# A change to a kernel

A Trainium2 kernel in raw Bass. Each change is traced through the code before it is run; then its result is given, and at the end why.

## The inputs

From the reference program:

~~~python
D_MODEL = 1024
BATCH = 1
SEQ = 128
DEPTH = 2
DEC_BATCH = 1
DEC_SEQ = 256
PAST_LEN = 128
GRID_W = 64
EPS = 1e-6
N_MOD = 6
POOL_GROUPS = 4
POOL_WINDOWS = (2, 4, 8, 16)
POOL_DIM = D_MODEL // 2
POOL_GROUP_DIM = POOL_DIM // POOL_GROUPS
ATT_HEADS = 4
ATT_QK_DIM = 64
ATT_V_DIM = 2 * ATT_QK_DIM
ATT_QK_TOTAL = ATT_HEADS * 2 * ATT_QK_DIM
ATT_DIM = ATT_HEADS * ATT_V_DIM
ROPE_BASE = 10000.0
Q_BLOCK = 128
SSD_DIM = D_MODEL // 2
SSD_HEAD_DIM = 64
SSD_HEADS = SSD_DIM // SSD_HEAD_DIM
SSD_GROUPS = 2
SSD_STATE = 128
SSD_CONV_W = 3
SSD_CHUNK = 128
SSD_XBC_DIM = SSD_DIM + 2 * SSD_GROUPS * SSD_STATE
MIX_DIM = POOL_DIM + ATT_DIM + SSD_DIM
IN_SIZES = (POOL_DIM, ATT_QK_TOTAL, ATT_QK_TOTAL, ATT_DIM, SSD_DIM, SSD_XBC_DIM, 2 * SSD_HEADS)
IN_DIM = sum(IN_SIZES)
FFN_DIM = ((8 * D_MODEL // 3 + 127) // 128) * 128
FFN_CONV_W = 3
kernel_name = 'hybrid_flow_prefix_trunk'
~~~

The reference program's inputs, by name, type and shape:

~~~text
x_prompt: float32 [1, 128, 1024]
x_sample: float32 [1, 256, 1024]
c: float32 [1, 1024]
cache_attn_k: float32 [1, 2, 128, 4, 2, 64]
cache_attn_v: float32 [1, 2, 128, 4, 128]
state_ssd: float32 [1, 2, 2, 8, 64, 128]
c_ctx: float32 [1024]
w_mod: float32 [2, 1024, 6144]
b_mod: float32 [2, 6144]
norm1_g: float32 [2, 1024]
w_in: float32 [2, 1024, 3600]
pool_w: float32 [2, 4, 128, 128]
pool_scale: float32 [2, 512]
att_lambda: float32 [2, 4, 64]
att_subln_g: float32 [2, 128]
ssd_conv_w: float32 [2, 3, 1024]
ssd_conv_b: float32 [2, 1024]
ssd_dt_bias: float32 [2, 2, 8]
ssd_A_log: float32 [2, 2, 8]
ssd_D: float32 [2, 8]
ssd_norm_g: float32 [2, 512]
w_gate: float32 [2, 1024, 3072]
b_gate: float32 [2, 3072]
w_branch: float32 [2, 1536, 1024]
w_out: float32 [2, 1024, 1024]
norm2_g: float32 [2, 1024]
ffn_w_up: float32 [2, 1024, 5632]
ffn_conv_w: float32 [2, 3, 5632]
ffn_conv_b: float32 [2, 5632]
ffn_w_down: float32 [2, 2816, 1024]
final_norm_g: float32 [1024]
~~~

## The kernel

This version passes the check below. Parts that the changes do not touch are left out, as marked.

~~~python
from contextlib import ExitStack
import numpy as np
import concourse.bass as bass
from concourse import mybir
F32 = mybir.dt.float32
F32R = mybir.dt.float32r
ALU = mybir.AluOpType
ACT = mybir.ActivationFunctionType
AX = mybir.AxisListType
P = 128
D = 1024
KT = D // P
DEPTH = 2
SEQ, LAT, PAST = 128, 256, 128
GRID_W = 64
EPS = 1e-6
CTX0 = LAT
T = CTX0 + SEQ
SEGS = ((0, LAT), (CTX0, T))
# ... lines 20 to 28 left out
ULAT, UCTX = PADL, PADL + LAT + 2 * PADL
# ... lines 30 to 95 left out
    kind, j, part = UNITS[u]
    if kind == VV:
        return [G_OF[(VV, c)] for c in range(NCH)] if part == 3 else []
    if kind == BRANCH:
        return [G_OF[(BRANCH, j)], G_OF[(BRANCH, j + 1)]]
    if kind == DOWN:
        return [G_OF[(DOWN, j)]] if part == 2 else []
    return [G_OF[(kind, j)]]
def head_slots(p):
    return [j for j in (2 * p, 2 * p + 1)] + [KT + j for j in (2 * p, 2 * p + 1) if j in PE_SCALE]
def mod_places():
    order = [*range(3 * KT), *range(4 * KT, MOD_G2), *range(3 * KT, 4 * KT), *range(MOD_G2, MODT)]
    tiles = [(l, m) for l in range(DEPTH) for m in order][MOD_HEAD:]
    units = []
    for l in range(DEPTH):
        units += [(l, u) for u in FRONT if u not in ROTATED] + [(l, u) for u in (*LATE, *OUT_MODS)]
        units += [(l, UP0 + 5 * i + 7) for i in range(MODT - MOD_G2)]
        if l + 1 < DEPTH:
            units += [(l, DOWN0 + i) for i in range(MOD_HEAD + 2) if i not in (8, 17)]
    return dict(zip(units, tiles, strict=True))
MOD_PLACES = mod_places()
G2_LAST = [max(u for (_l, u), t in MOD_PLACES.items() if t == (lw, MODT - 1)) for lw in range(DEPTH)]
def mod_after(l, u):
    return MOD_PLACES.get((l, u))
MODS = [(l, u) for l in range(DEPTH) for u in range(NU) if mod_after(l, u)]
MOD_NO = {lu: i for i, lu in enumerate(MODS)}
MOD_LEAD = 4
def stream_order():
    order = []
    for n in range(DEPTH * NU + MOD_LEAD):
        if n < DEPTH * NU:
            order.append((n // NU, "w", n % NU))
        l, u = divmod(n - MOD_LEAD, NU)
        if n >= MOD_LEAD and (l, u) in MOD_NO:
            order.append((l, "mod", u))
    return order
STREAM = stream_order()
NS = len(STREAM)
COLS = {}
for _u, (_k, _j, _c) in enumerate(UNITS):
    COLS[_u] = P * (DOWN_CUTS[_c][1] - DOWN_CUTS[_c][0]) if _k == DOWN else P * KT
PAR = {}
_at = 0
for _name, _n in (("n2g", KT), ("pscale", 4), ("subg", 1), ("li", 1), ("oml", 1),
                  ("cw", 24), ("cb", 8), ("ssdg", 4), ("ssdD", 4), ("bgate", 24), ("fw", 6 * FT), ("fb", 2 * FT),
                  ("dtb", 16), ("alog", 16), ("lam", 4 * QK), ("wdt", KT * 16), ("plw", 4 * P)):
    PAR[_name] = (_at, _n)
    _at += _n
NPAR = _at
NBIAS = DEPTH * (MODT + KT)
TAB = {}
_at = 0
for _name, _n in (("ident", P), ("eps", 1), ("sel", 16), ("ones", P), ("le", P), ("ge", P),
                  ("negf", P), ("negb", P), ("cos", LAT), ("sin", LAT), ("edge", 64)):
    TAB[_name] = (_at, _n)
    _at += _n
NTAB = _at
TAB_FIRST = TAB["le"][0]
TASKS = tuple((h, chunks) for h in range(HEADS) for chunks in ((0,), (1, 2)))
NATT = len(TASKS)
HALF = P // 2
VALUES = tuple([(i, TASKS[i][1][0])] + ([(i - 1, 2)] if i and i % 2 == 0 else []) + ([(i, 2)] if i == NATT - 1 else [])
               for i in range(NATT))
SCORE_AT = {NCH * (i // 2) + i % 2: i for i in range(NATT)}
TURN_AT = {NCH * (i // 2) + 1 + 2 * (i % 2): i for i in range(NATT)}
VALUE_AT = {NCH * (i // 2) + 2 + 2 * (i % 2): i for i in range(NATT)}
def last_part(i):
    return NCH * TASKS[i][0] + TASKS[i][1][-1]
NY = NCH * SSD_G
NMISC = 11
NCONV = 8 + 2 * FT
M_DT, M_DTT, M_SM, M_PW, M_SSD, M_N2 = 1, 2, 3, 4, 8, 10
S_TASKS = ((0, 0), (1, 1))
ENDS_KEEP, ENDS_WEIGH, ENDS_COPY, ENDS_OUT = BRANCH0 + 7, (OUT0, OUT0 + 1), DOWN0 + 3, DOWN0 + 6
ROTATE_SLOTS = (0, 1, 2, 3, 5, 6)
SLOT_PW, SLOT_X, SLOT_A, SLOT_S, SLOT_Y = 4, 14, 17, 17, 19
SLOT_LN = SLOT_X + 1
SLOT_WDC = 7
POOLING = (UU0 + 4, UU0 + 6, UU0 + 9, UU0 + 12)
Y_SLOTS = 2
# ... lines 176 to 181 stand in the diff
def scan_task(s, lag=0):
    y_, rest = divmod(s - lag - SLOT_Y, Y_SLOTS)
    return y_ if rest == 0 and 0 <= y_ < NY else None
CONTEXT_STEPS = tuple(SLOT_Y + Y_SLOTS * y for y in range(2 * SSD_G, NY))
def norm_number(l, nth):
    return 2 * l + nth - 1
def count(l, per, i):
    return l * per + i + 1
class Steps:
    def __init__(self, eng, sem):
        self.eng, self.sem, self.n = eng, sem, 0
    def then(self, ins):
        ins.then_inc(self.sem, 1)
        self.n += 1
        self.eng.wait_ge(self.sem, self.n)
def tables():
    t = np.zeros((P, NTAB), np.float32)
    def put(name, a):
        at, n = TAB[name]
        t[:, at:at + n] = a
    i, j = np.arange(P)[:, None], np.arange(P)[None, :]
    put("ident", i == j)
    put("ones", 1.0)
    put("le", i <= j)
    put("ge", i >= j)
    put("negf", np.where(j >= i, 0.0, NEG))
    put("negb", np.where(j <= i, 0.0, NEG))
    tok = np.arange(LAT)
    half = QK // 2
    inv = (np.float32(10000.0) ** (-np.arange(0, half, 2, dtype=np.float32) / np.float32(half))).astype(np.float32)
    ang = np.zeros((P, LAT), np.float32)
    sign = np.zeros((P, 1), np.float32)
    for p in range(P):
        d = p % QK
        pos = (tok // GRID_W if d < half else tok % GRID_W).astype(np.float32)
        ang[p] = pos * inv[d % (half // 2)]
        sign[p] = -1.0 if d % half < half // 2 else 1.0
    put("cos", np.cos(ang))
    put("sin", np.sin(ang) * sign)
    edge = np.zeros((4, 2, PADL), np.float32)
    for g, w in enumerate(WINDOWS):
        h = w // 2
        for k in range(PADL):
            edge[g, 0, k] = 1.0 / (min(k, h) + h)
            tail = PADL - k
            edge[g, 1, k] = 1.0 / (min(tail, h) + h)
    put("edge", edge.reshape(1, 64))
    put("eps", EPS)
    put("sel", np.arange(P)[:, None] % 16 == np.arange(16)[None, :])
    return t
def build(nc, wstream, whead, par, bias, tab, xs, xp, cvec, cvec_rows, kc, vc, st0, fng, y, newk, newv, news):
    ctx = ExitStack()
    with ctx:
        def sb(name, shape, dt=F32, where=ctx):
            return where.enter_context(nc.sbuf_tensor(name, shape, dt))
        def sem(name):
            return ctx.enter_context(nc.semaphore(name))
        raw = sb("raw", [P, NRAW, P * KT])
        rawm = sb("rawm", [P, NMOD, P * KT])
        wh = sb("wh", [P, NHL, P * KT], F32R)
        wl = sb("wl", [P, NHL, P * KT], F32R)
        x = sb("x", [P, KT, T])
        hh = sb("hh", [P, KT, T], F32R)
        hl = sb("hl", [P, KT, T], F32R)
        with ExitStack() as a:
            gates = sb("gates", [P, 24, T], where=a)
            xbc = sb("xbc", [P, 8, T], where=a)
            zz = sb("zz", [P, 4, T], where=a)
            ut = sb("ut", [P, 4, UW], where=a)
            ot = sb("ot", [P, HEADS, T], where=a)
        with ExitStack() as a:
            sb("under_gates", [P, 24, T], where=a)
            osh = sb("osh", [P, 4, T], F32R, where=a)
            osl = sb("osl", [P, 4, T], F32R, where=a)
        with ExitStack() as a:
            ah = sb("ah", [P, FT, T], F32R, where=a)
            al = sb("al", [P, FT, T], F32R, where=a)
        with ExitStack() as a:
            junk_front = sb("junk_front", [P, 2, D], where=a)
        with ExitStack() as a:
# ... lines 262 to 271 left out
        with ExitStack() as a:
# ... lines 273 to 275 left out
            pr = sb("pr", [P, 2, 2, PAST + LAT], where=a)
            at_ = sb("at", [P, 2 * (PAST + LAT) + P], where=a)
# ... lines 278 to 313 left out
        tb = sb("tb", [P, NTAB])
# ... lines 315 to 350 left out
        mixes = ctx.enter_context(nc.psum_tensor("mixes", [P, 3, 512], F32))
        mix5 = mixes[:, 0, :]
        mix6 = mixes[:, 1, :]
        mix7 = mixes[:, 2, :]
        dtc = gates[:, 13, :]
        head_bank = [(mix7, mix5)[p % 2][:, 8 * (p // 2):8 * (p // 2) + 8] for p in range(KT // 2)]
# ... lines 357 to 359 left out
        def score_banks(t):
            if t < 2:
                return mix5[:, 0:PAST + LAT], mix6[:, 0:PAST + LAT]
# ... lines 363 to 367 left out
        def turned(i):
            a0 = (PAST + LAT) * (i % 2)
            return at_[:, a0:a0 + P * (3 if i % 2 == 0 else 4)]
        def value_bank(t):
            return (mix5, mix7, mix6)[t][:, LAST]
# ... lines 373 to 379 left out
        def tab_(name):
            at, n = TAB[name]
            return tb[:, at:at + n]
        ident, ones, le, ge = (tab_(n) for n in ("ident", "ones", "le", "ge"))
# ... lines 384 to 540 left out
        def _(sp):
            sp.dma_start(cs[:, :], cvec).then_inc(cs_in, 16)
            sp.dma_start(bm[:, :], bias).then_inc(cs_in, 16)
            sp.dma_start(tb[:, 0:TAB_FIRST], tab[:, 0:TAB_FIRST]).then_inc(ones_in, 16)
# ... lines 545 to 548 left out
            sp.dma_start(x[:, :, 0:LAT], xs).then_inc(x_in, 16)
            sp.dma_start(x[:, :, CTX0:T], xp).then_inc(x_in, 16)
            load_head(1)
            for i, (l, kind, u) in enumerate(STREAM):
# ... lines 553 to 556 left out
                if i == JOINT + 1:
                    sp.dma_start(tb[:, TAB_FIRST:NTAB], tab[:, TAB_FIRST:NTAB]).then_inc(tab_in, 16)
# ... lines 559 to 573 left out
        def _(pool):
# ... lines 575 to 595 left out
            def clear_pads(l):
# ... lines 597 to 600 left out
                for c0, c1 in ((0, PADL), (ULAT + LAT, UCTX), (UCTX + SEQ, UW)):
# ... lines 602 to 644 left out
                    pool.dma_start(bank[:, :], row.partition_broadcast(P)).then_inc(rows_in[d], 16)
            pool.wait_ge(head_done, KT // 2)
            pool.dma_start(fg[:, :], fng).then_inc(fg_in, 16)
            for l in range(DEPTH):
                if l:
                    pool.wait_ge(mod_used, sum(lu[0] < l for lu in MODS))
                    pool.wait_ge(st_out, 32 * l)
                else:
                    pool.wait_ge(h_lo, SP_N1 + KT)
                load_cache(l)
                for u in range(NU):
                    if u == OUT0:
                        pool.wait_ge(mod_used, sum(lu < (l, OUT0) for lu in MODS))
                        pool.wait_ge(gb_done, count(l, 24, 23))
                        pool.dma_start(crow[:, :, :], cvec_rows).then_inc(crow_in, 16)
                    if u + AHEAD in POOL_LO:
                        lo(l, u + AHEAD)
                    if u == 4:
                        clear_pads(l)
                    if u in POOLING:
                        pooling(l, POOLING.index(u))
                    if u == MIX0 + 8:
                        pool.wait_ge(qk_done, count(l, 2 * HEADS, 2 * HEADS - 1))
                        pool.dma_start(newk[l], kt_[:, :, PAST + CTX0:PAST + T]).then_inc(k_out, 16)
                        pool.wait_ge(v_in, count(l, NCH, NCH - 1))
                        pool.dma_start(newv[l], vv[:, 3, :]).then_inc(v_out, 16)
                    if u == MIX0 + SLOT_RUNS:
                        put_runs(l)
                    if u - MIX0 in ROW_SLOTS:
                        load_rows(l, ROW_SLOTS.index(u - MIX0))
                    if u == MIX0 + SLOT_X:
                        pool.wait_ge(av_done, count(l, NATT, NATT - 1))
                        pool.wait_ge(k_out, 16 * (l + 1))
                        pool.wait_ge(v_out, 16 * (l + 1))
                        for d in range(2):
                            pool.dma_start(hst[:, d, :], st0[l, d]).then_inc(state_in, 16)
                    if u == ENDS_OUT:
                        for d in range(2):
                            pool.wait_ge(ends_kept, count(l, 2, d))
                            pool.dma_start(news[l, d], ends[:, d, :]).then_inc(st_out, 16)
                    if u == MIX0 + SLOT_RMS:
                        for g in range(2):
                            pool.wait_ge(zsq_done, 2 * l + g + 1)
                            nc.gpsimd.tensor_tensor(rst[:, 2 * g, :], rst[:, 2 * g, :], rst[:, 2 * g + 1, :], ALU.add) \
                                .then_inc(zsq_sum, 1)
                    if BRANCH0 + 5 <= u < BRANCH0 + 9:
                        for j in (2 * (u - BRANCH0 - 5), 2 * (u - BRANCH0 - 5) + 1):
                            pool.wait_ge(gb_done, count(l, 24, KT + j))
                            nc.gpsimd.tensor_tensor(gates[:, j, :], gates[:, j, :], gates[:, KT + j, :], ALU.add) \
                                .then_inc(mg_done, 1)
                    if u == LATE_ROWS - 2:
                        pool.wait_ge(qk_done, count(l, 2 * HEADS, 2 * HEADS - 1))
                        pool.wait_ge(op_done, count(l, 4, 3))
                        pool.dma_start(crow_late[:, :, :], cvec_rows).then_inc(crow_in, 16)
                    if u == DOWN0 + 2 and l + 1 < DEPTH:
                        pool.wait_ge(h_full, count(l, NFULL, NFULL - 1))
                        load_params(l + 1)
                    if u >= DOWN0 and UNITS[u][2] == 2:
                        if u == DOWN0 + 2:
                            pool.wait_ge(misc_done, count(l, NMISC, M_N2))
                        sum_square(UNITS[u][1], norm_number(l + 1, 0))
            pool.wait_ge(st_out, 32 * DEPTH)
            pool.wait_ge(k_out, 16 * DEPTH)
            pool.wait_ge(v_out, 16 * DEPTH)
        @block.tensor
        def _(pe):
            mm = nc.tensor.matmul
            def mean_squares(l, i):
                n = norm_number(l, i == M_N2)
                misc_turn(l, i)
                pe.wait_ge(sq_sum, POOLED_SQ * (n + 1))
                for (a0, a1), bank in zip(SEGS, SUM_BANKS):
                    mm(bank[:, a0:a1], ones, sqa[:, a0:a1], start=True, stop=False)
                pe.wait_ge(sq_done, KT + (KT - 1) * (n + 1))
                for (a0, a1), bank in zip(SEGS, SUM_BANKS):
                    mm(bank[:, a0:a1], ones, th[:, (KT - 2) % 2, a0:a1], start=False, stop=False)
                pe.wait_ge(sq_last, 2 * n + 1)
                mm(mz[:, A0:A1], ones, th[:, (KT - 1) % 2, A0:A1], start=False, stop=True).then_inc(sum_half, 1)
                pe.wait_ge(sq_last, 2 * n + 2)
                mm(mix5[:, B0:B1], ones, th[:, (KT - 1) % 2, B0:B1], start=False, stop=True).then_inc(misc_done, 1)
# ... lines 725 to 730 stand in the diff
                        last = mm(acc[2 * v + k // 4][:, P * (k % 4):P * (k % 4) + P],
                                  cpad[:, k, v:v + 1].to_broadcast([P, P]), ident, start=True, stop=True)
                    last.then_inc(rows_made, 1)
            def head_transposes(j):
                n = PE_SCALE.index(j)
                pe.wait_ge(head_in[j], 16)
                if n == 0:
                    pe.wait_ge(crow_ready, 2)
                    pe.wait_ge(rs_ready, 1)
                for half in range(2):
                    if n:
                        pe.wait_ge(wt_in, 2 * n + half - 1)
                    for i in range(4):
                        last = nc.tensor.transpose(wt_bank[half][:, P * i:P * i + P],
                                                   head[:, 2 * j + 1, P * (4 * half + i):P * (4 * half + i) + P], ident)
                    last.then_inc(wt_done, 1)
            def shift_products(j):
                p, i = divmod(j, 2)
                if p and i == 0:
                    pe.wait_ge(part_in, p)
                pe.wait_ge(head_in[j], 16)
                for k in range(KT):
                    g = k % 4
                    last = mm(mix6[32 * g:32 * g + 32, P * i:P * i + P], cpad[:, k, :], head[:, 2 * j, P * k:P * k + P],
                              start=(k < 4), stop=(k >= 4))
                return last
            def scale_products(j):
                p = j // 2
                n, at = PE_SCALE.index(j), P * head_slots(p).index(KT + j)
                for k in range(KT):
                    g = k % 4
                    if g == 0:
                        pe.wait_ge(wt_in, 2 * n + k // 4 + 1)
                    last = mm(mix6[32 * g:32 * g + 32, at:at + P], cpad[:, k, :], wt[:, n % NWT, k, :],
                              start=(k < 4), stop=(k >= 4))
                return last
            def head_sums(p):
                pe.wait_ge(part_in, p + 1)
                for i in range(len(head_slots(p))):
                    last = mm(head_bank[p][:, 2 * i:2 * i + 2], part[:, P * i:P * i + P], tab_("sel")[:, 0:2],
                              start=True, stop=True)
                last.then_inc(head_done, 1)
            def first_joint():
                def weights(i, k):
                    return wh[:, i, P * k:P * k + P], wl[:, i, P * k:P * k + P]
                def high_products(k, i):
                    w1, w2 = weights(i, k)
                    mm(acc[i][:, 0:T], w1, hh[:, k, :], start=(k == 0), stop=False)
                    mm(acc[i][:, 0:T], w2, hh[:, k, :], start=False, stop=False)
                def low_product(k, i):
                    return mm(acc[i][:, 0:T], weights(i, k)[0], hl[:, k, :], start=False, stop=(k == KT - 1))
                def tile(k, between=None):
                    if k == 0:
                        for i in range(JOINT):
                            wait_lo(pe, i)
                    pe.wait_ge(h_hi, count(0, NSPLIT, SP_N1 + k))
                    for i in range(JOINT):
                        high_products(k, i)
                    if between is not None:
                        head_sums(between)
                    pe.wait_ge(h_lo, count(0, NSPLIT, SP_N1 + k))
                    for i in range(JOINT):
                        last = low_product(k, i)
                        if i == 0 and k == KT - 3:
                            last.then_inc(joint_left, 1)
                for p in range(1, KT // 2):
                    j = 2 * p
                    if j in PE_SCALE:
                        head_transposes(j)
                        shift_products(j)
                        if p > 1:
                            tile(j - 3)
                        scale_products(j)
                        shift_products(j + 1).then_inc(part_done, 1)
                    else:
                        shift_products(j)
                        shift_products(j + 1).then_inc(part_done, 1)
                        tile(j - 3)
                    tile(j - 2, between=p)
                tile(KT - 3)
# ... lines 811 to 824 left out
            def first_squares():
                for j in range(KT):
                    pe.wait_ge(sq_done, j + 1)
                    last = mm(mz, ones, sq0[:, j, :], start=(j == 0), stop=(j == KT - 1))
# ... lines 829 to 834 left out
            def three(out, sh, sl, mhi, mlo, start, stop):
                mm(out, sh, mhi, start=start, stop=False)
                mm(out, sh, mlo, start=False, stop=False)
                return mm(out, sl, mhi, start=False, stop=stop)
            def unit(l, u):
# ... lines 840 to 881 left out
                else:
# ... lines 883 to 892 left out
                    for k in late:
                        pe.wait_ge(h_hi, count(l, NSPLIT, first + k))
                        w1, w2 = blk(k)
                        mm(bank[:, 0:T], w1, srch[:, k, :], start=False, stop=False)
                        mm(bank[:, 0:T], w2, srch[:, k, :], start=False, stop=False)
                    for k in late:
                        pe.wait_ge(h_lo, count(l, NSPLIT, first + k))
                        last = mm(bank[:, 0:T], blk(k)[0], srcl[:, k, :], start=False, stop=(k == KT - 1))
                last.then_inc(unit_used, 1)
            def joint(l, u0, split0):
# ... lines 903 to 916 left out
                for k in range(KT - 2):
                    pe.wait_ge(h_hi, count(l, NSPLIT, split0 + k))
                    for i in range(JOINT):
                        w1, w2 = weights(i, k)
                        mm(banks[i][:, 0:T], w1, hh[:, k, :], start=(k == 0), stop=False)
                        mm(banks[i][:, 0:T], w2, hh[:, k, :], start=False, stop=False)
                    pe.wait_ge(h_lo, count(l, NSPLIT, split0 + k))
                    for i in range(JOINT):
                        last = mm(banks[i][:, 0:T], weights(i, k)[0], hl[:, k, :], start=False, stop=False)
# ... lines 926 to 931 left out
                mm(banks[0][:, 0:T], w1, hh[:, KT - 1, :], start=False, stop=False)
                mm(banks[0][:, 0:T], w2, hh[:, KT - 1, :], start=False, stop=False)
                pe.wait_ge(h_lo, count(l, NSPLIT, split0 + KT - 1))
                mm(banks[0][:, 0:T], w1, hl[:, KT - 1, :], start=False, stop=True).then_inc(unit_used, 1)
# ... lines 936 to 938 left out
            def time_steps(l):
                misc_turn(l, M_DT)
                pe.wait_ge(par_ready, l + 1)
                for half, src in enumerate((hh, hl)):
                    for k in range(KT):
                        g = 32 * (k % 4)
                        last = mm(mz[g:g + 32, :], wd[:, k, :], src[:, k, :].bitcast(F32),
                                  start=(half == 0 and k < 4), stop=(half == 1 and k >= 4))
                last.then_inc(misc_done, 1)
            def time_transposes(l):
                misc_turn(l, M_DTT)
                for c in range(NCH):
                    last = mm(mz[:, 16 * c:16 * c + 16], dtc[:, CHUNK0[c]:CHUNK0[c] + P], tab_("sel"),
                              start=True, stop=True)
                last.then_inc(misc_done, 1)
            def cumulative(l):
# ... lines 955 to 958 left out
                for d in range(2):
                    mm(mz[:, n * d:n * d + n], tri[d], a3[:, :, SSD_H * d:SSD_H * d + SSD_H], start=True, stop=True)
                mm(mz[:, 2 * n:4 * n], ones, adt[:, :], start=True, stop=True)
                pe.wait_ge(ada_done, l + 1)
                for c in range(NCH):
                    for d in range(2):
                        last = mm(mz[32 * c:32 * c + 32, 2 * P:3 * P], ada[:, c, d, :], tri[d], start=(d == 0), stop=(d == 1))
                last.then_inc(misc_done, 1)
            def scores(l, i):
# ... lines 968 to 976 left out
                for t in chunks:
                    nk, k0 = (PAST + LAT, 0) if t < 2 else (SEQ, PAST + CTX0)
                    for m_, out in enumerate(score_banks(t)):
                        q = slice(QK * m_, QK * m_ + QK)
                        for n in range(2):
                            half = slice(HALF * n, HALF * n + HALF)
                            tok = slice(CHUNK0[t] + HALF * n, CHUNK0[t] + HALF * n + HALF)
                            last = mm(out[half, :], qt[q, h, tok], kt_[q, h, k0:k0 + nk], start=True, stop=True)
                last.then_inc(s_done, 1)
            def transposes(l, i):
# ... lines 987 to 991 left out
                for b in range(3):
                    last = nc.tensor.transpose(mix7[:, P * b:P * b + P], pr[:, i % 2, 0, P * b:P * b + P], ident)
                if i % 2:
                    last = nc.tensor.transpose(mix7[:, LAST], weight_tiles(i, 2)[0], ident)
                last.then_inc(tr_done, 1)
            def values(l, i):
# ... lines 998 to 1004 left out
                for n, t in VALUES[i]:
                    h = TASKS[n][0]
                    tiles = (0, 1, 2) if t < 2 else (3,)
                    for b, v in enumerate(tiles):
                        last = mm(value_bank(t), turned(n)[:, P * v:P * v + P], vv[:, v, P * h:P * h + P],
                                  start=(b == 0), stop=(b == len(tiles) - 1))
                last.then_inc(av_done, 1)
            def chunk(l, c):
# ... lines 1013 to 1018 left out
                for j in range(4):
                    nc.tensor.transpose(mix5[:, P * j:P * j + P], xbc[:, j, tok], ident)
                for g in range(2):
                    nc.tensor.transpose(mix6[:, P * g:P * g + P], xbc[:, 4 + g, tok], ident)
                for g in range(2):
                    last = mm(mix6[:, P * (2 + g):P * (3 + g)], xbc[:, 4 + g, tok], xbc[:, 6 + g, tok],
                              start=True, stop=True)
                last.then_inc(xt_done, 1)
            def chunk_state(l, k):
# ... lines 1028 to 1032 left out
                    pe.wait_ge(at_done, count(l, NATT, NATT - 1))
                for g in range(2):
                    last = mm(mix7[:, 2 * P * g:2 * P * g + 2 * P], bg[:, c, P * g:P * g + P],
                              xw[:, 2 * P * g:2 * P * g + 2 * P], start=True, stop=True)
                last.then_inc(cst_done, 1)
            def end_states(l):
                pe.wait_ge(xwe_done, 2 * (l + 1))
                for d, bank in enumerate((mix6, mix7)):
                    for g in range(2):
                        last = mm(bank[:, 2 * P * g:2 * P * g + 2 * P], bge[:, P * g:P * g + P],
                                  xwe[:, d, 2 * P * g:2 * P * g + 2 * P], start=True, stop=True)
                    last.then_inc(ends_done, 1)
            def scan_out(l, y_):
                c, g = divmod(y_, 2)
                pe.wait_ge(m_done, count(l, NY, y_))
                if y_:
                    pe.wait_ge(yz_done, count(l, NY, y_ - 1))
                else:
                    pe.wait_ge(st_done, count(l, 2, 1))
                    pe.wait_ge(state_in, 32 * (l + 1))
                def term(i, n):
                    h = 4 * g + i
                    hs = slice(SSD_P * h, SSD_P * h + SSD_P)
                    ms = slice(P * i, P * i + P)
                    if n == 0:
                        return xt[:, c, hs], ee[:, 0, ms]
                    d = n - 1
                    return hst[:, (0, 3)[d] if c == 0 else (2, 1)[d], hs], eb[:, d, ms]
                nt = 3 if c < 2 else 1
                for i0 in (0, 2):
                    for n in range(nt):
                        for i in (i0, i0 + 1):
                            out = mix7[64 * (i % 2):64 * (i % 2) + 64, P * (i // 2):P * (i // 2) + P]
                            s_, m_ = term(i, n)
                            last = mm(out, s_, m_, start=(n == 0), stop=(n == nt - 1))
                last.then_inc(y_done, 1)
            def mixers(l, s):
                if s in VALUE_AT:
                    values(l, VALUE_AT[s])
                if s in SCORE_AT:
                    scores(l, SCORE_AT[s])
                if s in TURN_AT:
                    transposes(l, TURN_AT[s])
                if s == 0:
                    time_steps(l)
                if s == 1:
                    time_transposes(l)
                if s == 3:
                    cumulative(l)
                if SLOT_PW <= s < SLOT_PW + 4:
                    j = s - SLOT_PW
                    misc_turn(l, M_PW + j)
                    pe.wait_ge(pooled, count(l, 4, j))
                    mm(mz, prm_("plw", P * j, P), gates[:, 16 + j, :], start=True, stop=True).then_inc(misc_done, 1)
                if SLOT_X <= s < SLOT_X + NCH:
                    if s == SLOT_X:
                        pe.wait_ge(exp_done, count(l, HEADS * NCH, last_part(NATT - 1)))
                    chunk(l, s - SLOT_X)
                if SLOT_A <= s < SLOT_A + 2:
                    pe.wait_ge(rooted, l + 1)
                    if s == SLOT_A:
                        pe.wait_ge(xt_in, count(l, NCH, NCH - 1))
                    else:
                        pe.wait_ge(on_done, count(l, HEADS, 1))
                    for i, bank in enumerate((mix5, mix6)):
                        for t in range(NCH):
                            last = nc.tensor.transpose(bank[:, CHUNK0[t]:CHUNK0[t] + P],
                                                       ot[:, 2 * (s - SLOT_A) + i, CHUNK0[t]:CHUNK0[t] + P], ident)
                        last.then_inc(ot_done, 1)
                if SLOT_S <= s < SLOT_S + 2:
                    chunk_state(l, s - SLOT_S)
                if scan_task(s, Y_SLOTS) is not None:
                    scan_out(l, scan_task(s, Y_SLOTS))
                if s == SLOT_RMS + 1:
                    misc_turn(l, M_SSD)
                    pe.wait_ge(xt_in, count(l, NCH, NCH - 1))
                    for g, bank in enumerate(SUM_BANKS):
                        pe.wait_ge(zsq_sum, 2 * l + g + 1)
                        mm(bank[:, 0:T], ones, rst[:, 2 * g, :], start=True, stop=True).then_inc(misc_done, 1)
            pe.wait_ge(cs_ready, 1)
# ... lines 1113 to 1118 stand in the diff
            first_joint()
            for l in range(DEPTH):
                if l:
                    mean_squares(l, 0)
                    fill_gap()
                for u in range(NU):
                    if u in (0, UP0):
                        if u:
                            mean_squares(l, M_N2)
                            end_states(l)
                        if l or u:
                            joint(l, u, SP_N2 if u else SP_N1)
                    elif u not in (1, 2, UP0 + 1, UP0 + 2):
                        unit(l, u)
                    if MIX0 <= u <= MIX0 + SLOT_RMS + 1:
                        mixers(l, u - MIX0)
            mean_squares(DEPTH, 0)
        @block.scalar
        def _(act):
            af = nc.scalar.activation
            step = Steps(act, act_step)
            eps = tab_("eps")
            def hi(l, u):
                act.wait_ge(raw_in[raw_slot(u)], raw_value(l, u))
                if l * NU + u in BEHIND:
                    s = (l * NU + u) % NHL
                    act.wait_ge(joint_left, BEHIND.index(l * NU + u) + 1)
                    af(wh[:, s, 0:LEFT], raw[:, raw_slot(u), 0:LEFT], ACT.Copy).then_inc(hi_left, 1)
                    act.wait_ge(unit_used, l * NU + u - NHL + 1)
                    af(wh[:, s, LEFT:D], raw[:, raw_slot(u), LEFT:D], ACT.Copy).then_inc(hi_done, 1)
                    return
                if l * NU + u >= NHL:
                    act.wait_ge(unit_used, l * NU + u - NHL + 1)
                s, n = (l * NU + u) % NHL, COLS[u]
                af(wh[:, s, 0:n], raw[:, raw_slot(u), 0:n], ACT.Copy).then_inc(hi_done, 1)
            def inv_rms(l, i, n):
                if i == 0 and l == 0:
                    act.wait_ge(misc_done, count(l, NMISC, i))
                    step.then(af(rs[:, :], mz, ACT.Ln, bias=eps, scale=1.0 / n))
                    af(rs[:, :], rs[:, :], ACT.Exp, scale=-0.5).then_inc(rs_ready, 1)
                    return
                if i:
                    act.wait_ge(h_full, count(l, NFULL, F_N1 + KT - 1))
                else:
                    act.wait_ge(h_full, count(l - 1, NFULL, F_N2 + KT - 1))
                act.wait_ge(sum_half, norm_number(l, i == M_N2) + 1)
                step.then(af(rs[:, A0:A1], mz[:, A0:A1], ACT.Ln, bias=eps, scale=1.0 / n))
                af(rs[:, A0:A1], rs[:, A0:A1], ACT.Exp, scale=-0.5).then_inc(rs_half, 1)
                act.wait_ge(misc_done, count(l, NMISC, i))
                step.then(af(rs[:, B0:B1], mix5[:, B0:B1], ACT.Ln, bias=eps, scale=1.0 / n))
                af(rs[:, B0:B1], rs[:, B0:B1], ACT.Exp, scale=-0.5).then_inc(rs_ready, 1)
            def high(l, full, dst, src):
                if full is not None:
                    act.wait_ge(h_full, count(l, NFULL, full))
                af(dst, src, ACT.Copy).then_inc(h_hi, 1)
            def ahead(l, u):
                n = l * NU + u + AHEAD
                if n < DEPTH * NU:
                    hi(n // NU, n % NU)
            def affine(b, scale, shift0, j):
                for v, (a0, a1) in enumerate(SEGS):
                    last = af(b[:, a0:a1], b[:, a0:a1], ACT.Identity, bias=mod[:, shift0 + j, v:v + 1],
                              scale=scale[:, j, v:v + 1])
                step.then(last)
            def transposed(j):
                n = PE_SCALE.index(j)
                if n >= NWT:
                    act.wait_ge(part_done, PE_SCALE[n - NWT] // 2 + 1)
                for half in range(2):
                    act.wait_ge(wt_done, 2 * n + half + 1)
                    af(wt[:, n % NWT, 4 * half:4 * half + 4, :].rearrange("p k c -> p (k c)"), wt_bank[half],
                       ACT.Copy).then_inc(wt_in, 1)
            def head_part(p):
                act.wait_ge(part_done, p + 1)
                if p:
                    act.wait_ge(head_done, p)
                n = P * len(head_slots(p))
                af(part[:, 0:n], mix6[:, 0:n], ACT.Copy).then_inc(part_in, 1)
            def first_high(j):
                b = ring[j % 4]
# ... lines 1199 to 1266 left out
            def evac(l, g):
# ... lines 1268 to 1283 left out
                elif kind == UU:
                    act.wait_ge(pads, l + 1)
                    af(ut[:, j, ULAT:ULAT + LAT], bank[:, 0:LAT], ACT.Copy)
# ... lines 1287 to 1325 left out
            def mixers(l, s):
                if s in TURN_AT:
# ... lines 1328 to 1331 left out
                    af(turned(i), mix7[:, 0:P * (3 if i % 2 == 0 else 4)], ACT.Copy).then_inc(at_done, 1)
# ... lines 1333 to 1407 left out
            for l in range(DEPTH):
# ... lines 1409 to 1418 left out
                for u in range(NU):
# ... lines 1420 to 1426 left out
                    if ENDS_COPY <= u < ENDS_COPY + 2:
                        d = u - ENDS_COPY
                        act.wait_ge(ends_done, count(l, 2, d))
                        af(ends[:, d, :], (mix6, mix7)[d][:, :], ACT.Copy).then_inc(ends_kept, 1)
# ... lines 1431 to 1494 left out
        def _(dve):
# ... lines 1496 to 1666 left out
            def rotate(l, kind, j):
                b = gates[:, 14 + (kind == KK), 0:LAT]
                dst = qt[:, j, 0:LAT] if kind == QQ else kt_[:, j, PAST:PAST + LAT]
# ... lines 1670 to 1721 left out
            def softmax_max(l, i):
                dve.wait_ge(s_done, count(l, NATT, i))
                for n, t in enumerate(TASKS[i][1]):
                    both = mixes[:, 0:2, 0:PAST + LAT] if t < 2 else mixes[:, 0:2, LAST]
# ... lines 1726 to 1758 left out
            def enter_state(l, k):
# ... lines 1760 to 1766 left out
                tt(hst[:, 2 + k, :], hst[:, 2 + k, :], mix7[:, :], ALU.add).then_inc(st_done, 1)
# ... lines 1768 to 1791 left out
            def gate_z(l, y_):
# ... lines 1793 to 1795 left out
                for i in range(2):
                    t_ = 2 * g + i
                    step.then(stt(out=cv[:, 0, P * i:P * i + P], in0=xbc[:, t_, tok], scalar=prm_("ssdD", t_),
                                  in1=mix7[:, P * i:P * i + P], op0=ALU.mult, op1=ALU.add))
# ... lines 1800 to 2061 left out
def kernel(**inputs):
# ... lines 2063 to 2130 left out
    return tuple(np.ascontiguousarray(a[None]) for a in (yt[CTX0:], yt[:LAT], nk, nv, ns))
~~~

## The check

Each version is built for the chip and then run in the instruction-level simulator with its race detector on. The run must end, and the outputs must be finite and agree with the reference within bounds. A version can fail by a data race, a semaphore race, a deadlock, NaN or inf, wrong values, a read of memory that it has not written, or a refusal by the build. The simulator fills memory that was never written with NaN and refuses most reads of bytes that still belong to an earlier tile.

## Change 1, to the kernel above

~~~diff
--- before.py
+++ after.py
@@ -176,6 +176,7 @@
 SLOT_RMS = SLOT_Y + Y_SLOTS * NY + 1
 Y_PARTS = ((0, 2), (2, 5), (5, 7))
 GAP_PRODUCTS = 3
+WAIT_PRODUCTS = 6
 SLOT_SPLIT = U_OF[(GATE, 23, 0)] - MIX0
 SLOT_RUNS = 5
 ROW_SLOTS = (SLOT_Y - 2,) + tuple(SLOT_Y + Y_SLOTS * y + 1 for y in range(NY - 1))
@@ -725,6 +726,9 @@
             def fill_gap():
                 for _ in range(GAP_PRODUCTS):
                     mm(mix6[:, 0:T], ident, tb[:, 0:T], start=True, stop=True)
+            def fill_wait():
+                for _ in range(WAIT_PRODUCTS):
+                    mm(mix7[:, 0:T], ident, tb[:, 0:T], start=True, stop=True)
             def conditioning_rows():
                 for v in range(2):
                     for k in range(KT):
@@ -1113,6 +1117,7 @@
             pe.wait_ge(ones_in, 16)
             conditioning_rows()
             shift_products(0)
+            fill_wait()
             first_squares()
             shift_products(1).then_inc(part_done, 1)
             head_sums(0)
~~~

### Trace

1. The hunks, in order.
 - Hunk 1 adds the constant `WAIT_PRODUCTS = 6`.
 - Hunk 2 adds `fill_wait()`: six matmuls into `mix7[:, 0:T]`, stationary `ident`, moving `tb[:, 0:T]`, each `start=True, stop=True`, with no semaphore.
 - Hunk 3 calls it on the tensor queue between `shift_products(0)` and `first_squares()`.
 - Touched: PSUM bank `mix7` columns 0..383 and SBUF `tb` columns 0..383. No increment or wait is added.

2. Shapes. `T = CTX0 + SEQ` = 256 + 128 = 384. The output is 384 fp32 = 1536 bytes, inside the 2 KiB bank that `mixes[:, 2, :]` names, and the moving width of 384 is under 512. `ident` is `tb[:, 0:128]`, so K = 128 and M = 128, all F32. Operands come from SBUF and the output goes to PSUM, which is legal for the tensor engine.

3. Does `mix7` hold anything live at that point? Before the call, `conditioning_rows()` writes `acc[...]` and `shift_products(0)` writes `mix6[32 * g:32 * g + 32, 0:P]`. Afterwards `head_sums(0)` writes columns 0..3 of `head_bank[0]`, which is `mix7[:, 0:8]`, on the same engine with `start=True`. The Trainium skill's PSUM page says matmul writes land in issue order, so the later write wins on those columns. Its `start=True` clears the bits over the bank, and the filler is complete in itself, so no partial sum is lost. A printed reader of `head_bank` before `head_done` does not exist. The bank use closes on the `head_sums` line.

4. Who has written `tb[:, 0:384]` when the filler reads it? Table offsets from the loop: `ident` 0..127, `eps` 128, `sel` 129..144, `ones` 145..272, `le` 273..400, then `ge` and the rest. Hence `TAB_FIRST = TAB["le"][0]` = 128 + 1 + 16 + 128 = 273.

5. The early load is `sp.dma_start(tb[:, 0:TAB_FIRST], tab[:, 0:TAB_FIRST]).then_inc(ones_in, 16)`, covering columns 0..272. The tensor queue has `pe.wait_ge(ones_in, 16)` before `conditioning_rows()`, so those columns are safe. Columns 273..383, which are 111 columns of `le`, are not in this transfer.

6. The remaining columns come from `sp.dma_start(tb[:, TAB_FIRST:NTAB], ...).then_inc(tab_in, 16)` under `if i == JOINT + 1` inside the stream loop. The joint covers units 0, 1 and 2 (`elif u not in (1, 2, ...)`), so `JOINT` is taken as 3 and the load follows four stream entries. On the same SP queue it comes behind both `x` loads and `load_head(1)`.

7. Does any wait ahead of the filler carry `tab_in`? The printed tensor prefix has `cs_ready` and `ones_in`; `shift_products(0)` adds `head_in[0]` (with `p` = 0, no `part_in`). A few lines near `pe.wait_ge(cs_ready, 1)` are in the diff and show no `tab_in`. None of these semaphores is incremented by the second table transfer.

8. First trip: columns 273..383 of the moving operand are read with the second transfer not waited for. The `x` tensors alone are 128 × 8 × 384 × 4 = 1.5 MiB queued ahead of it, and stream tiles of up to 512 KiB each follow, so the second table load is several microseconds behind what the filler needs. The bytes are then still the never-written fill. Trips 2 to 6 repeat the same read.

9. Is the existing `fill_gap()` a counterexample? It has the same operand `tb[:, 0:T]`, but is called only under `if l:`, after layer 0, whose `cumulative(l)` has used `le` and `ge` as `tri`. The full table is in use by then. It gives the new early call no cover.

10. Second aspect: the transfer's write of columns 273..383 has no printed wait on the filler's reads, since the filler increments nothing. Later increments from the tensor queue might order some of it, through left-out stream lines 553 to 556. An unordered read and write of the same bytes is therefore also possible. NaN in `mix7` columns 273..383 would be overwritten by later `start=True` users, so outputs are a lesser concern.

11. Ranking: the moving operand spans 111 columns that only the later, unwaited transfer writes. With the traffic ahead of it, the read of never-written table columns is expected to be met first; the data race on the same bytes comes next. A deadlock, build refusal or wrong finite value has no support here.

Verdict before the run: it reads memory that it has not written, or goes out of bounds (chance of passing: 4 in 100).

### Result

The version read memory that it had not written, or went out of bounds.

~~~text
RuntimeError: Attempt to read data for sbuf tensor tb (id: 65) accessed memory that's partially uninitialized
~~~

## Trying a fix

Steps 4 to 8 already found this fault. The message's tensor `tb` is the moving operand `tb[:, 0:T]`; its partially uninitialized part is columns 273 to 383. The repair must keep the filler's reads within the columns that `ones_in` covers.

~~~diff
--- before.py
+++ after.py
@@ -729,5 +729,5 @@
             def fill_wait():
                 for _ in range(WAIT_PRODUCTS):
-                    mm(mix7[:, 0:T], ident, tb[:, 0:T], start=True, stop=True)
+                    mm(mix7[:, 0:2 * P], ident, tb[:, 0:2 * P], start=True, stop=True)
             def conditioning_rows():
                 for v in range(2):
~~~

Columns 0 to 255 lie inside the first table transfer, which covers 0 to 272, and the tensor queue has waited for `ones_in` before them. No semaphore count or allocation changes, and `head_sums(0)` still overwrites `mix7[:, 0:4]` in issue order. The remaining risk is a left-out early user of bank `mix7`, which the first fault may have hidden; nothing printed shows one. Chance of passing: 94 in 100.

The patched version passed the check.

The run confirms that the narrowed read and the rest of the kernel pass the check; it was not run on a chip. The patch cures the fault without adding order. It gives up a third of the filler: six products stream 256 columns each, 1536 in all against 2304. The message names `tb` but no columns; 273 to 383 come from the code. `fill_gap()` keeps its wider read, which this passing run includes. Keeping the reads within the first load is not the only repair, as "must" in the try suggests: a wait for `tab_in` before the filler would also order the wider read. It would hold back the early products, it was not run, and the left-out lines of the SP queue do not show whether it could deadlock.

## Why change 1 failed

The rule comes from the check, which refuses a read of memory not written; the column bounds come from the code. Before the change, the printed early products took from `tb` only `ident`, `ones` and `sel`, all inside the first load.

On a chip, not run, the products are only filler: old or half-landed table bytes would reach only `mix7` columns 273..383, which later `start=True` users such as `transposes` overwrite before any printed read of them. On the printed lines only the checker objects.

The trace in hindsight. The forecast was right. Step 8 decided it, with step 4's 273 and step 5's wait on `ones_in`.

Step 3's "A printed reader of `head_bank` before `head_done` does not exist" is true of the printed lines, but it proves nothing about the whole kernel: the evacuating code is largely left out. The result of the change does not test this.

Step 6 takes `JOINT` as 3, a guess from the units excluded; its definition is left out. Step 8's "several microseconds" was not measured.

Step 10's race is not reported; the filler of the patched version no longer touches columns of the second load.

To carry over. When a new early instruction reads a buffer that is loaded in pieces, check that every column it reads lies in a piece whose landing is ordered before it, by that engine's own wait or through a chain of waits on other engines, even if a later instruction reads the same slice safely.
